# A change to a kernel

A Trainium2 kernel in Tile. Each change is traced through the code before it is run; then its result is given, and at the end why.

## The inputs

From the reference program:

~~~python
D_MODEL = 1024
BATCH = 1
SEQ = 1024
DEPTH = 2
GRID_W = 64
CHUNK = 128
Q_BLOCK = 128
D_A = D_MODEL // 2
H_A = 8
HD_A = D_A // H_A
D_B = D_MODEL // 2
HEAD_DIM = 64
H_B = D_B // HEAD_DIM
KV_HEADS = 2
Q_PER_KV = H_B // KV_HEADS
D_KV = KV_HEADS * HEAD_DIM
ROPE_AXIS_DIM = HEAD_DIM // 2
ROPE_THETA = 10000.0
EPS = 1e-6
SPLITS = (D_A, D_A, D_A, D_B, D_KV, D_KV, D_B)
D_IN = sum(SPLITS)
D_MIX = D_A + D_B
DEPTH_2 = 1
N_MIXERS = 4
NORM_EPS = 1e-6
GLA_HEADS = 4
GLA_DK = D_MODEL // 2
GLA_DV = D_MODEL
GLA_RANK = 16
GLA_TAU = 16.0
GLA_CHUNK = 64
GLA_IN = 2 * GLA_DK + 2 * GLA_DV + GLA_RANK
RWKV_HEAD = 64
RWKV_HEADS = D_MODEL // RWKV_HEAD
RWKV_DECAY_RANK = 64
RWKV_A_RANK = 64
RWKV_GATE_RANK = 128
RWKV_GN_EPS = 64e-5
RWKV_SHIFT_MIXES = 6
SB_HEADS = 16
SB_HEAD_DIM = D_MODEL // SB_HEADS
SB_BLOCK = 128
ML_HEADS = 4
ML_DK = D_MODEL // 2
ML_DV = D_MODEL
ML_CHUNK = 64
ML_IN = 2 * ML_DK + 2 * ML_DV + 2 * ML_HEADS
FFN_DIM = 2816
CONV_WIDTH = 3
def setup_inputs(seed=0):
    out = dict(first_inputs(seed))
    for name, value in second_inputs(seed + 1).items():
        if name != "x":
            out[name + "_2"] = value
    return out
def setup_inputs(seed=0):
    import zlib
    import numpy as np
    out = dict(_drawn_inputs(seed))
    spreads = {}
    factors = {'ln_a_b': 2.915,
     'q_norm_g': 8.0,
     'k_norm_g': 8.0,
     'l0_norm1_2': 3.939,
     'l0_gla_b_alpha_2': 3.648,
     'l0_gla_out_norm_2': 8.0,
     'l0_norm2_2': 6.1,
     'l0_ffn_conv_b_2': 6.28,
     'final_norm_2': 2.891}
    for name, (base, spread) in spreads.items():
        noise = np.random.default_rng([zlib.crc32(name.encode()), seed]).standard_normal(out[name].shape)
        drawn = base * np.exp(spread * noise) if base else spread * noise
        out[name] = jnp.asarray(drawn.astype(out[name].dtype))
    for name, factor in factors.items():
        out[name] = (out[name] * factor).astype(out[name].dtype)
    return out
~~~

## The kernel

This version passes the check below.

~~~python
from contextlib import ExitStack
import numpy as np
import concourse.bass as bass
import concourse.tile as tile
from concourse import mybir
F32 = mybir.dt.float32
F32R = mybir.dt.float32r
U32 = mybir.dt.uint32
AF = mybir.ActivationFunctionType
ALU = mybir.AluOpType
AX = mybir.AxisListType
PSUM = bass.MemoryType.PSUM
DRAM = bass.MemoryType.DRAM
EPS = 1e-6
NT = 8
KT = 8
FT = 22
N_WARM = 20
ALPHA, SB = 3, 1
FG, DEC = 3, 0
W5 = (87, 88, 91, 92, 93)
def build(tc, a):
    nc = tc.nc
    seq = [0]
    def T(pool, shape, tag, dt=F32, bufs=None):
        seq[0] += 1
        return pool.tile(shape, dt, tag=tag, name=f"{tag}_{seq[0]}", bufs=bufs)
    def opened(stack, name, side="left"):
        return stack.enter_context(tc.tile_pool(name=name, bufs=1, side=side, reuse_waits="tile"))
    def opened_psum(stack, name):
        return stack.enter_context(tc.tile_pool(name=name, bufs=1, space=PSUM, reuse_waits="tile"))
    def tt(out, in0, in1, op, eng=None):
        (eng or nc.vector).tensor_tensor(out=out, in0=in0, in1=in1, op=op)
    def stt(out, in0, scalar, in1, op0, op1):
        nc.vector.scalar_tensor_tensor(out=out, in0=in0, scalar=scalar, in1=in1, op0=op0, op1=op1)
    def mm(out, lhsT, rhs, start, stop):
        nc.tensor.matmul(out, lhsT, rhs, start=start, stop=stop)
    def act(out, in_, func, **kw):
        nc.scalar.activation(out=out, in_=in_, func=func, **kw)
    def load(out, in_):
        nc.sync.dma_start(out=out, in_=in_)
    def split(hi, lo, src, on_act=False):
        if on_act:
            nc.scalar.copy(hi, src)
        else:
            nc.vector.tensor_copy(hi, src)
        tt(lo, src, hi, ALU.subtract)
    top = ExitStack()
    top.enter_context(tc.manual_schedule(engines={mybir.EngineType.PE}))
    cst = opened(top, "cst")
    dram = top.enter_context(tc.tile_pool(name="dram", bufs=1, space=DRAM))
    ident = T(cst, [128, 128], "ident")
    load(ident, a["cst"][:, 0:128])
    identr = T(cst, [128, 128], "identr", F32R)
    nc.vector.tensor_copy(identr, ident)
    nhalf = T(cst, [128, 8], "nhalf")
    nc.vector.memset(nhalf, -0.5)
    def rstd_of(ss, n=1):
        v = T(cst, [128, n], f"ve{n}", bufs=4)
        nc.vector.tensor_scalar(out=v, in0=ss, scalar1=EPS, scalar2=None, op0=ALU.add)
        r = T(cst, [128, n], f"rs{n}", bufs=4)
        tt(r, v, nhalf[:, 0:n], ALU.pow, nc.gpsimd)
        return r
    def bcast(p, src, n, tag, bufs=1):
        t = T(p, [128, n], tag, bufs=bufs)
        load(t, src.broadcast_to([128, n]))
        return t
    xpool = opened(top, "xpool")
    def big(i, dt=F32R):
        return T(xpool, [128, 8192], f"X{i}", dt)
    def hT_half(i):
        return big(i).rearrange("p (s k t) -> p s k t", s=2, k=KT)
    class Weights:
        def __init__(self, names, p, p5, n5):
            self.p, self.p5, self.n5 = p, p5, n5
            self.chunks = [a[m][i] for m in names for i in range(a[m].shape[0])]
            self.done = []
            self.at = 0
        def get(self, n=1, ahead=4, on_act=False):
            i, self.at = self.at, self.at + n
            self.fill(ahead, on_act)
            return self.done[i:i + n]
        def fill(self, ahead, on_act=False):
            while len(self.done) < min(self.at + ahead, len(self.chunks)):
                i = len(self.done)
                raw = T(self.p, [128, 1024], "raw", bufs=2)
                load(raw, self.chunks[i])
                if i < 62 and (i - 62) % 8 > 2 or i in W5:
                    w = T(self.p5, [128, 2, 1024], "w5", F32R, bufs=5)
                else:
                    w = T(self.p, [128, 2, 1024], "w", F32R, bufs=3)
                split(w[:, 0], w[:, 1], raw, on_act)
                self.done.append(w)
    def to_T(src, dst, c0, ps_pool, n, k0=0):
        for j in range(0, n, 4):
            ps = T(ps_pool, [128, 4, 128], "tr", bufs=2)
            for k in range(4):
                nc.tensor.transpose(ps[:, k], src[:, (j + k) * 128:(j + k + 1) * 128], ident)
            split(dst[:, 0, k0 + j:k0 + j + 4, c0:c0 + 128],
                  dst[:, 1, k0 + j:k0 + j + 4, c0:c0 + 128], ps, on_act=True)
    def norm_scale(xt, xn, g, junk=None):
        ss = T(cst, [128, 1], "ss", bufs=4)
        act(xn if junk is None else junk, xt, AF.Square, scale=1.0 / 32, accum_out=ss)
        r = rstd_of(ss)
        stt(xn, xt, r, g, ALU.mult, ALU.mult)
    def steps3(ps, L, R, ks, first, last):
        for k in ks:
            mm(ps, L(k, 0), R(k, 0), k == first, False)
            mm(ps, L(k, 0), R(k, 1), False, False)
            mm(ps, L(k, 1), R(k, 0), False, k == last)
    def mm3(ps, L, R, n):
        steps3(ps, L, R, range(n), 0, n - 1)
    def stat(hT, t):
        h, c = hT[t // 4], (t % 4) * 128
        return lambda k, s: h[:, s, k, c:c + 128]
    def wcols(ws, ncol):
        per = 1024 // ncol
        v = [w.rearrange("p s (k c) -> p s k c", c=ncol) for w in ws]
        return lambda k, s: v[k // per][:, s, k % per, :]
    def tok(src, t):
        return src[t * 128:(t + 1) * 128, :]
    class Norms:
        def __init__(self, src, g, tile=None, ps_pool=None, ahead=2):
            self.src, self.g, self.tile, self.ps, self.ahead = src, g, tile, ps_pool, ahead
            self.raw, self.ready, self.at, self.hT = [], [], 0, []
        def fetch(self, xt=None):
            xt = self.tile("xt") if xt is None else xt
            load(xt, tok(self.src, len(self.raw)))
            self.raw.append(xt)
        def start(self, xn=None, junk=None):
            t = len(self.ready)
            if t < NT:
                if t == len(self.raw):
                    self.fetch()
                xn = self.tile("xn") if xn is None else xn
                norm_scale(self.raw[t], xn, self.g, junk)
                self.ready.append(xn)
        def turn(self, j):
            if self.at % 4 == 0 and j == 0:
                self.hT.append(hT_half(self.at // 4))
            t = self.at
            to_T(self.ready[t][:, 512 * j:], self.hT[t // 4], (t % 4) * 128, self.ps, 4, 4 * j)
            self.at += j
        def next(self):
            if self.at == NT:
                return
            while len(self.ready) < min(NT, self.at + self.ahead):
                self.start()
            self.turn(0)
            self.turn(1)
            self.start()
    x_cur = a["x"]
    sW = ExitStack()
    pW = opened(top, "pW")
    W = Weights(["w_in0", "w_out0", "w_in1", "w_out1", "gla_w_in", "gla_w_out", "w_up", "w_down"],
                pW, opened(sW, "pW5"), 94)
    g_pre = T(cst, [128, 1024], "gpre")
    norms = Norms(x_cur, g_pre)
    for l in range(2):
        sP = ExitStack()
        psL = opened_psum(sP, f"psA{l}")
        def tr(dt=F32):
            return T(psL, [128, 4, 128], "tr", dt, bufs=2)
        x_new = T(dram, [1024, 1024], f"x{l}")
        q_d = T(dram, [1024, 512], f"q{l}")
        y_d = T(dram, [1024, 512], f"y{l}")
        gb_d = T(dram, [512, 1024], f"gb{l}")
        sE = ExitStack()
        pE = opened(sE, f"pE{l}", "right")
        vn = [T(pE, [128, NT, 512], f"vn{s}", F32R) for s in range(2)]
        sN = ExitStack()
        pN = opened(sN, f"pN{l}", "right")
        norms.tile, norms.ps = lambda tag: T(pN, [128, 1024], tag, bufs=2), psL
        if l == 0:
            norms.fetch()
            load(g_pre, a["pre_g"][0:1, :].broadcast_to([128, 1024]))
            warm = tr()
            for _ in range(N_WARM):
                mm(warm[:, 0], ident, ident, True, True)
            norms.start()
            ws = W.get(4, 0, True)
            norms.start()
            norms.next()
        else:
            norms.start()
            norms.start()
            ws = W.get(4)
        hT = norms.hT
        lng = bcast(pE, a["ln_a_g"][l:l + 1, :], 512, "lng")
        lnb = bcast(pE, a["ln_a_b"][l:l + 1, :], 512, "lnb")
        sb = T(pE, [128, 8], "sb")
        load(sb, a["sb"][l])
        def token_block(ws, ncol, use, after=None, mid=None):
            for t in range(NT):
                ps = T(psL, [128, 512], "mm", bufs=6)[:, 0:ncol]
                for ks in (range(0, 4), range(4, KT)):
                    steps3(ps, stat(hT, t), wcols(ws, ncol), ks, 0, KT - 1)
                    if mid is not None and ks[0] == 0:
                        mid(t)
                use(t, ps)
                if after is not None:
                    after(t)
        def use_v(t, ps):
            st = T(pE, [128, 6], "bn", bufs=2)
            nc.vector.bn_stats(out=st, in_=ps)
            mv = T(pE, [128, 2], "mv", bufs=2)
            nc.vector.bn_aggr(out=mv, in_=st)
            r = rstd_of(mv[:, 1:2])
            v1 = T(pE, [128, 512], "t1", bufs=4)
            stt(v1, ps, mv[:, 0:1], lng, ALU.subtract, ALU.mult)
            stt(v1, v1, r, lnb, ALU.mult, ALU.add)
            split(vn[0][:, t], vn[1][:, t], v1, on_act=True)
        token_block(ws, 512, use_v, lambda t: t >= l and norms.next(), lambda t: l == t == 0 and norms.next())
        sN.close()
        sY = ExitStack()
        pY = opened(sY, f"pY{l}", "right")
        yA = T(pY, [128, NT, 512], "yA")
        wsT = W.get()[0]
        def spatial(h):
            ps = T(psL, [128, 512], "mm", bufs=6)
            mm3(ps, lambda k, s: wsT[:, s, h * 128:h * 128 + 128],
                lambda k, s: vn[s][:, :, h * 64:h * 64 + 64], 1)
            act(yA[:, :, h * 64:h * 64 + 64], ps.rearrange("p (c d) -> p c d", d=64),
                AF.Identity, bias=sb[:, h:h + 1])
        late = []
        def use_g(t, ps):
            th = T(pE, [128, 512], "t1", bufs=4)
            act(th, ps, AF.Tanh, scale=0.5)
            stt(th, th, 1.0, ps, ALU.add, ALU.mult)
            late.append((t, th))
            if t >= 2:
                while late:
                    i, x = late.pop(0)
                    stt(yA[:, i], x, 0.5, yA[:, i], ALU.mult, ALU.mult)
        def after_g(t):
            if t == 1:
                for h in range(8):
                    spatial(h)
        token_block(W.get(4), 512, use_g, after_g)
        def use_u(t, ps):
            tt(yA[:, t], ps, yA[:, t], ALU.mult)
            load(tok(y_d, t), yA[:, t])
        token_block(W.get(4), 512, use_u)
        sY.close()
        sE.close()
        sR = ExitStack()
        pR = opened(sR, f"pR{l}")
        Kst = T(pR, [128, 2, 2, 1024], "K", F32R)
        V = T(pR, [128, NT, 2, 192], "V", F32R)
        sT_ = ExitStack()
        pT = opened(sT_, f"pT{l}", "right")
        cs = T(cst, [128, 1024], "gpost").rearrange("p (j t d) -> p j t d", j=2, t=NT)
        load(cs, a["rope"])
        tab = T(pT, [128, 2, 2, NT, 64], "tab")
        for i, nm, sc in ((1, "k_norm_g", 1.0), (0, "q_norm_g", 0.125)):
            g = bcast(pT, a[nm][l:l + 1, :], 64, "g64")
            gsw = T(pT, [128, 64], "gsw")
            gv, sv = (x.rearrange("p (b u i) -> p b u i", u=2, i=16) for x in (g, gsw))
            for u in range(2):
                nc.vector.tensor_copy(sv[:, :, u], gv[:, :, 1 - u])
            for j, x in enumerate((g, gsw)):
                stt(tab[:, i, j], cs[:, j], sc, x.unsqueeze(1).broadcast_to([128, NT, 64]), ALU.mult, ALU.mult)
        def rope(dst, ps, n, i, t):
            sq = T(pT, [128, n * 64], f"sq{n}", bufs=n // 4 or 1)
            act(sq, ps, AF.Square, scale=0.125)
            hv = lambda x: x.rearrange("p (h d) -> p h d", d=64)
            s = T(pT, [128, n], f"s{n}", bufs=2)
            nc.vector.tensor_reduce(out=s, in_=hv(sq), axis=AX.X, op=ALU.add)
            r = rstd_of(s, n)
            qn = T(pT, [128, n * 64], f"qn{n}", bufs=2)
            tt(hv(qn), hv(ps), r.unsqueeze(2).broadcast_to([128, n, 64]), ALU.mult)
            tt(hv(dst), hv(qn), tab[:, i, 0, t].unsqueeze(1).broadcast_to([128, n, 64]), ALU.mult)
            w4 = lambda x: x.rearrange("p (h b u i) -> p h b u i", b=2, u=2, i=16)
            st4 = tab[:, i, 1, t].rearrange("p (b u i) -> p b u i", u=2, i=16)
            for u in range(2):
                tt(w4(sq)[:, :, :, u, :], w4(qn)[:, :, :, 1 - u, :],
                   st4[:, :, u, :].unsqueeze(1).broadcast_to([128, n, 2, 16]), ALU.mult, nc.gpsimd)
            tt(dst, dst, sq, ALU.add)
        kds = {}
        def use_kv(t, ps):
            vv = ps[:, 128:256].rearrange("p (v d) -> p v d", d=64)
            nc.scalar.copy(V[:, t, :, 0:64], vv)
            tt(V[:, t, :, 64:128], vv, V[:, t, :, 0:64], ALU.subtract)
            nc.scalar.copy(V[:, t, :, 128:192], V[:, t, :, 0:64])
            kr = T(pT, [128, 128], "kr")
            rope(kr, ps[:, 0:128], 2, 1, t)
            kd = kds[t] = T(pT, [128, 2, 128], "kd", F32R, bufs=3)
            split(kd[:, 0], kd[:, 1], kr)
        def turn_k(t):
            kd = kds.pop(t)
            pk = tr(F32R)[:, 0:2]
            for s in range(2):
                nc.tensor.transpose(pk[:, s], kd[:, s], identr)
            for v in range(2):
                for e in range(2):
                    nc.scalar.copy(Kst[64 * e:64 * e + 64, :, v, t * 128:t * 128 + 128], pk[64 * v:64 * v + 64])
        token_block(W.get(2), 256, use_kv, lambda t: turn_k(t - 2) if t >= 2 else None)
        qTs, qss = {}, {}
        def use_q(t, ps):
            qr = T(pT, [128, 512], "t1", bufs=2)
            rope(qr, ps, 8, 0, t)
            if t == 0:
                qss[0] = T(pT, [128, 8, 2, 64], "qs", F32R)
                split_q(0, qr)
            else:
                load(tok(q_d, t), qr)
        def split_q(qt, q):
            split(qss[qt][:, :, 0], qss[qt][:, :, 1], q.rearrange("p (h d) -> p h d", d=64))
        def prep_turn(g):
            qt, kv = divmod(g, 2)
            qT = qTs[g] = T(pR, [128, 4, 128], "qT", F32R, bufs=2)
            pq = tr(F32R)
            for k in range(4):
                nc.tensor.transpose(pq[:, k], qss[qt][:, 4 * kv + k].rearrange("p s d -> p (s d)"), identr)
            nc.scalar.copy(qT, pq)
        token_block(W.get(4), 512, use_q, lambda t: kds and turn_k(min(kds)))
        ws = W.get(4)
        def gate_b(u, ps, th):
            hf, j = 1 - u // 4, u % 4
            for k in range(0, KT, 2):
                steps3(ps, wcols(ws[j:j + 1], 128), lambda k, s: hT[hf][:, s, k, :], range(k, k + 2), 0, KT - 1)
                if k < KT - 2:
                    yield
            act(th, ps, AF.Tanh, scale=0.5)
            stt(th, th, 1.0, ps, ALU.add, ALU.mult)
            load(gb_d[j * 128:(j + 1) * 128, hf * 512:hf * 512 + 512], th)
            yield
        for u in range(6):
            for _ in gate_b(u, T(psL, [128, 512], "mm", bufs=6), T(pT, [128, 512], "t1", bufs=2)):
                pass
            if u in (1, 2):
                prep_turn(u - 1)
        sT_.close()
        sP.close()
        sB = ExitStack()
        psL = opened_psum(sB, f"psB{l}")
        pB = opened(sB, f"pB{l}", "right")
        pQ = opened(sB, f"pQ{l}", "right")
        g_post = bcast(cst, a["post_g"][l:l + 1, :], 1024, "gpost")
        g_pre = bcast(cst, a["pre_g"][1:2, :] if l == 0 else a["norm1"], 1024, "gpre")
        XB = big(1, F32).rearrange("p (u k) -> p u k", u=8)
        qf, ya = XB[:, 7, 0:512], XB[:, 7, 512:1024]
        count = [0, 0]
        Ps, gbs, pos, yTs = {}, {}, {}, {}
        def prep_load(qt):
            gbs[qt] = T(pB, [128, 4, 128], "gb", bufs=2)
            for j in (0, 2):
                load(gbs[qt][:, j:j + 2], gb_d[128 * j:128 * j + 256, qt * 128:qt * 128 + 128]
                     .rearrange("(j p) t -> p j t", p=128))
            if qt:
                load(qf, tok(q_d, qt))
                qss[qt] = T(pQ, [128, 8, 2, 64], "qs", F32R)
                split_q(qt, qf)
        def scores(g):
            qt, kv = divmod(g, 2)
            sm = T(pQ, [128, 4], "sm", bufs=3)
            P = {}
            for hh in (0, 2, 1, 3):
                ps = T(psL, [128, 1024], "S", bufs=2)
                for c in range(2):
                    for s in range(2):
                        mm(ps[:, 512 * c:512 * c + 512], qTs[g][:, hh],
                           Kst[:, s, kv, 512 * c:512 * c + 512], s == 0, s == 1)
                    if c == 0:
                        yield
                nm = T(pQ, [128, 1], "nm", bufs=4)
                nc.vector.reduce_max(out=nm, in_=ps, axis=AX.X, negate=True)
                P[hh] = XB[:, count[1] % 7]
                count[1] += 1
                act(P[hh], ps, AF.Exp, bias=nm, accum_out=sm[:, hh:hh + 1])
                if hh == 3:
                    ri = T(pQ, [128, 4], "ri", bufs=3)
                    nc.vector.reciprocal(ri, sm)
                    rb = T(pQ, [128, 4, 64], "rb")
                    nc.vector.tensor_copy(rb, ri.unsqueeze(2).broadcast_to([128, 4, 64]))
                    Ps[g] = P, rb
                yield
        def turn(g, u):
            qt, kv = divmod(g, 2)
            P, rb = Ps[g]
            pr, k2 = divmod(u, 4)
            ptr = tr().rearrange("p (k e) t -> p k e t", k=2)
            for k in range(2):
                for e in range(2):
                    kt = 2 * k2 + k
                    nc.tensor.transpose(ptr[:, k, e], P[pr + 2 * e][:, kt * 128:kt * 128 + 128], ident)
            PT = XA[:, count[0] % 8]
            count[0] += 1
            split(PT[:, 0], PT[:, 1], ptr, on_act=True)
            return PT
        def gate(g):
            qt, kv = divmod(g, 2)
            rb = Ps[g][1]
            pr_ = tr()[:, 0:2]
            for j in range(2):
                nc.tensor.transpose(pr_[:, j], rb[:, 2 * j:2 * j + 2].rearrange("p h d -> p (h d)"), ident)
            gr = gbs[qt][:, 2 * kv:2 * kv + 2]
            stt(gr, gr, 0.5, pr_, ALU.mult, ALU.mult)
        def attend(g, u, PT):
            qt, kv = divmod(g, 2)
            pr, k2 = divmod(u, 4)
            if k2 == 0:
                pos[pr] = T(psL, [128, 512], "po", bufs=1)[:, 0:256]
            po = pos[pr]
            for k in range(2):
                kt = 2 * k2 + k
                for s in range(2):
                    mm(po, V[:, kt, kv, pr * 64:pr * 64 + 128], PT[:, s, k].rearrange("p h t -> p (h t)"),
                       kt == 0 and s == 0, kt == 7 and s == 1)
            if k2 == 3:
                mine, other = slice(64 * pr, 64 * pr + 64), slice(64 - 64 * pr, 128 - 64 * pr)
                ol = T(pB, [128, 256], "ol")
                nc.scalar.copy(ol[mine], po[other])
                tt(ol[mine], po[mine], ol[mine], ALU.add)
                gr = gbs[qt][mine, 2 * kv:2 * kv + 2]
                tt(gr, ol[mine].rearrange("p (j t) -> p j t", j=2), gr, ALU.mult)
                if kv == 1 and pr == 1:
                    yb = yTs[qt, 1] = T(pB, [128, 2, 4, 128], "yb", F32R)
                    split(yb[:, 0], yb[:, 1], gbs.pop(qt), on_act=True)
        def turn_ya(qt):
            load(ya, tok(y_d, qt))
            yTs[qt, 0] = T(pB, [128, 2, 4, 128], "ya", F32R)
            to_T(ya, yTs[qt, 0], 0, psL, 4)
        def project(qt):
            xt = T(pB, [128, 1024], "xt")
            load(xt, tok(x_cur, qt))
            tmp = T(pB, [128, 1024], "tmp")
            ss = T(cst, [128, 2], "ss2", bufs=2)
            for c in range(2):
                ps = T(psL, [128, 512], "o", bufs=1)
                for k in range(KT):
                    steps3(ps, lambda k, s: yTs[qt, k // 4][:, s, k % 4, :], wcols(wo[4 * c:4 * c + 4], 512),
                           [k], 0, KT - 1)
                    if k < KT - 1:
                        yield
                sl = slice(512 * c, 512 * c + 512)
                act(tmp[:, sl], ps, AF.Square, scale=1.0 / 32, accum_out=ss[:, c:c + 1])
                tt(tmp[:, sl], ps, g_post[:, sl], ALU.mult)
                if c == 1:
                    s = T(cst, [128, 1], "ss", bufs=4)
                    tt(s, ss[:, 0:1], ss[:, 1:2], ALU.add)
                    r = rstd_of(s)
                    stt(xt, tmp, r, xt, ALU.mult, ALU.add)
                    load(tok(x_new, qt), xt)
                yield
        wo = W.get(8, 0)
        units = [gate_b(6, T(psL, [128, 512], "o", bufs=1), T(pB, [128, 1024], "xt")[:, 0:512]),
                 gate_b(7, T(psL, [128, 512], "po", bufs=1), T(pB, [128, 1024], "tmp")[:, 0:512])]
        for i, _ in enumerate(scores(0)):
            next(units[i // 4])
        XA = big(0).rearrange("p (u s k h t) -> p u s k h t", u=8, s=2, k=2, h=2)
        prep_load(0)
        norms = Norms(x_new, g_pre, ps_pool=psL)
        lag, queue, stepped = [], [], [None]
        def step(*ks):
            if queue and stepped[0] != (g, u) and queue[0][1] % 8 in ks:
                next(queue[0][0])
                stepped[0] = g, u
                queue[0][1] += 1
                if queue[0][1] == 16:
                    queue.pop(0)
        for g in range(2 * NT):
            qt, kv = divmod(g, 2)
            nxt = scores(g + 1) if g + 1 < 2 * NT else iter(())
            if kv == 0 and qt + 1 < NT:
                prep_load(qt + 1)
            if g == 2 * NT - 1:
                W.fill(FG, True)
            for u in range(8):
                if kv == 0 and u == 2 and qt > 0:
                    queue.append([project(qt - 1), 0])
                PT = turn(g, u)
                next(nxt, None)
                if u == 2:
                    gate(g)
                if u == 5 and g + 2 < 2 * NT:
                    prep_turn(g + 2)
                step(1, 2, 3, 4, 5, 6, 7)
                if kv == 1 and u == 7:
                    turn_ya(qt)
                lag.append((g, u, PT))
                if len(lag) > 3:
                    attend(*lag.pop(0))
                step(0)
                if g == 2 * NT - 1 and u in (1, 3, 5):
                    i = u // 2 + 1
                    norms.fetch(XB[:, i])
                    norms.start(XB[:, i], XB[:, 3 if i < 3 else 4])
        queue.append([project(NT - 1), 0])
        while lag:
            attend(*lag.pop(0))
        for p, n in queue:
            for i in range(n, 16):
                if p is queue[-1][0]:
                    for j in {0: (0, 1, 0), 2: (1,), 4: (0,), 6: (1,)}.get(i, ()):
                        norms.turn(j)
                next(p)
        sB.close()
        sR.close()
        x_cur = x_new
    x_new = T(dram, [1024, 1024], "xg")
    y_d = T(dram, [1024, 1024], "yg")
    sH = ExitStack()
    pY = opened(sH, "pY", "right")
    yTs = {0: [T(pY, [128, 2, 4, 128], f"yT{j}", F32R) for j in range(2)]}
    sG = ExitStack()
    pG = opened(sG, "pG", "right")
    pG4 = opened(sG, "pG4", "right")
    psG = opened_psum(sG, "psG")
    aT = T(pG, [128, 1024], "aT", F32R)
    wup = T(pG, [128, 512], "wup", F32R)
    mask = T(pG, [128, 128], "mask")
    load(mask, a["cst"][:, 128:256])
    cols = T(pG, [128, 3], "cols")
    load(cols, a["cst"][:, 256:259])
    fresh = T(pG, [128, 512], "fresh")
    nc.gpsimd.memset(fresh, 1.0)
    nc.gpsimd.memset(fresh.rearrange("p (c i) -> p c i", i=64)[:, :, 0:1], 0.0)
    was = T(pG, [128, 8, 128], "kk", F32R)
    def f4(dt=F32):
        return T(pG4, [128, NT, 128], "f4", dt, bufs=5)
    def pair():
        return T(W.p5, [128, 2, 1024], "w5", F32R, bufs=5)
    def f3(ps, L, R, start=True, stop=True):
        mm(ps, L[0], R[0], start, False)
        mm(ps, L[0], R[1], False, False)
        mm(ps, L[1], R[0], False, stop)
    norms.tile, norms.ps = lambda tag: f4().rearrange("p t i -> p (t i)"), psG
    norms.start()
    norms.start()
    on = bcast(cst, a["gla_out_norm"], 1024, "gpost")
    def gmm(n=512):
        return T(psG, [128, 512], "mm", bufs=2)[:, 0:n]
    def split_alpha():
        wal = f4()
        load(wal, a["w_alpha_down"])
        nc.vector.tensor_copy(was, wal)
        w4, r4 = (x.rearrange("p k (b u i) -> p k b u i", u=2, i=16) for x in (was, wal))
        tt(w4[:, :, :, 1], r4[:, :, :, 1], w4[:, :, :, 0], ALU.subtract)
        wu = f4().rearrange("p t i -> p (t i)")[:, 0:512]
        load(wu, a["w_alpha_up"])
        nc.vector.tensor_copy(wup, wu)
        nc.vector.tensor_scalar(out=wu, in0=wu, scalar1=cols[:, 0:1], scalar2=None, op0=ALU.mult)
        stt(wup, wup, cols[:, 1:2], wu, ALU.mult, ALU.add)
    def alpha_low():
        for hf in range(2):
            ps = gmm()
            for k in range(KT):
                for s in range(2):
                    mm(ps, was[:, k], hT[hf][:, s, k, :], k == 0 and s == 0, k == KT - 1 and s == 1)
            sl = aT[:, hf * 512:hf * 512 + 512]
            act(sl, ps, AF.Identity, bias=cols[:, 2:3])
            tt(sl[64:96], ps[64:96], sl[64:96], ALU.subtract)
    ch = lambda x: x.rearrange("p t (c i) -> p t c i", c=2)
    def decays(h):
        z = T(psG, [128, NT, 128], "big")
        flat = lambda x: x.rearrange("p t i -> p (t i)")
        bl = T(pG, [128, NT, 1], "bl")
        bs, ep, en = f4(), f4(), f4()
        parts = [slice(4 * hf, 4 * hf + 4) for hf in range(2)]
        for hf, ts_ in enumerate(parts):
            mm(flat(z[:, ts_]), wup[:, h * 128:h * 128 + 128], aT[:, hf * 512:hf * 512 + 512], True, True)
        for ts_ in parts:
            b = bs[:, ts_]
            act(b, z[:, ts_], AF.Abs)
            act(b, b, AF.Exp, scale=-1.0)
            act(b, b, AF.Ln, bias=1.0)
            stt(b, z[:, ts_], 0.0, b, ALU.min, ALU.subtract)
            nc.vector.tensor_tensor_scan(flat(b), fresh, flat(b), 0.0, ALU.mult, ALU.add)
            nc.vector.tensor_copy(bl[:, ts_], b[:, :, 63:64])
            tt(b[:, :, 0:64], b[:, :, 0:64], bl[:, ts_].broadcast_to([128, 4, 64]), ALU.subtract)
        for ts_ in parts:
            act(en[:, ts_], bs[:, ts_], AF.Exp, scale=-1.0 / 16)
            act(ep[:, ts_], bs[:, ts_], AF.Exp, scale=1.0 / 16)
        act(bl, bl, AF.Exp, scale=1.0 / 16)
        gd = T(pG, [128, NT - 1, 1], "gd")
        tt(gd, bl[:, 1:NT], ep[:, 0:NT - 1, 127:128], ALU.mult)
        return ep, en, gd
    def chunks(h, v, rs, kT, sT, qq, gd):
        S = Sp = None
        for t in range(NT):
            if t < NT - 1:
                pk = T(psG, [128, 512], "tr", bufs=2)[:, 0:256]
                f3(pk, kT(t), v(t))
            po = T(psG, [128, 512], "po", bufs=2)[:, 0:256]
            f3(po, sT(t), v(t), True, S is None)
            if S is not None:
                f3(po, qq(t), Sp, False, True)
            if t < NT - 1:
                Sn = T(pG, [128, 256], "S", bufs=2)
                if S is None:
                    nc.scalar.copy(Sn, pk)
                else:
                    stt(Sn, S, gd[:, t], pk, ALU.mult, ALU.add)
                S = Sn
                Sp = [T(pG, [128, 256], f"S{i}", F32R, bufs=SB) for i in range(2)]
                split(Sp[0], Sp[1], S, on_act=True)
            ss = T(cst, [128, 1], "ss", bufs=4)
            y = T(pG, [128, 256], "y", bufs=2)
            act(y, po, AF.Square, scale=1.0 / 16, accum_out=ss)
            r = rstd_of(ss)
            stt(y, po, r, on[:, h * 256:h * 256 + 256], ALU.mult, ALU.mult)
            stt(y, y, 0.5, rs[t], ALU.mult, ALU.mult)
            load(y_d[t * 128:t * 128 + 128, h * 256:h * 256 + 256], y)
            yield
    ws = W.get(2, 1)
    hT = norms.hT
    for h in range(4):
        if h:
            ws = W.get(2, 1)
        vs = [pair().rearrange("p s (t c) -> p s t c", t=4) for _ in range(2)]
        def of(x):
            return lambda t: [x[:, s, 128 * t:128 * t + 128] for s in range(2)]
        def v(t):
            return [vs[t // 4][:, s, t % 4] for s in range(2)]
        for t in range(NT):
            if h == 0 and t == 6:
                alpha_low()
            ps = gmm(256)
            for half in range(2):
                steps3(ps, stat(hT, t), wcols(ws, 256), range(4 * half, 4 * half + 4), 0, KT - 1)
                if half == 0 and (t == 6 if h == 0 else t == DEC):
                    dec = decays(h)
            split(*v(t), ps, on_act=True)
            if h == 0:
                if t:
                    norms.next()
                if t == ALPHA:
                    split_alpha()
        ep, en, gd = dec
        kk = T(pG, [128, NT, 128], "kk")
        ke = f4()
        ws = W.get(1, 2)
        for hf in range(2):
            ps = gmm().rearrange("p (t i) -> p t i", t=4)
            mm3(ps.rearrange("p t i -> p (t i)"), wcols(ws, 128), lambda k, s: hT[hf][:, s, k, :], KT)
            ts_ = slice(4 * hf, 4 * hf + 4)
            tt(kk[:, ts_], ps, en[:, ts_], ALU.mult)
            n = 4 - hf
            ts_ = slice(4 * hf, 4 * hf + n)
            tt(ke[:, ts_], kk[:, ts_], gd[:, ts_].broadcast_to([128, n, 128]), ALU.mult)
        qq = T(cst, [128, 1024], "gpre").rearrange("p (t i) -> p t i", t=NT)
        qp, kp = pair(), pair()
        halves = lambda x: x.rearrange("p s (t i) -> p s t i", t=NT)
        ws = W.get(1, 2)
        for hf in range(2):
            ps = gmm().rearrange("p (t i) -> p t i", t=4)
            mm3(ps.rearrange("p t i -> p (t i)"), wcols(ws, 128), lambda k, s: hT[hf][:, s, k, :], KT)
            ts_ = slice(4 * hf, 4 * hf + 4)
            stt(qq[:, ts_], ps, 128.0 ** -0.5, ep[:, ts_], ALU.mult, ALU.mult)
            split(halves(qp)[:, 0, ts_], halves(qp)[:, 1, ts_], qq[:, ts_], on_act=True)
            n = 4 - hf
            pt = T(psG, [128, 4, 128], "tr", bufs=2)[:, 0:n]
            for k in range(n):
                nc.tensor.transpose(pt[:, k], ke[:, 4 * hf + k], ident)
            ts_ = slice(4 * hf, 4 * hf + n)
            split(halves(kp)[:, 0, ts_], halves(kp)[:, 1, ts_], pt, on_act=True)
        rs = []
        sT = f4()
        nc.gpsimd.memset(sT, 0.0)
        sp = T(pG, [128, 2, 1024], "sp", F32R)
        run = chunks(h, v, rs, of(kp), of(sp), of(qp), gd)
        ws = W.get(2, 3 if h == 3 else 1)
        for t in range(NT):
            ps = gmm(256)
            for half in range(2):
                steps3(ps, stat(hT, t), wcols(ws, 256), range(4 * half, 4 * half + 4), 0, KT - 1)
                if half == 0 and t >= 6:
                    next(run)
            r_ = T(pG, [128, 256], "rs", bufs=3)
            rs.append(r_)
            act(r_, ps, AF.Tanh, scale=0.5)
            stt(r_, r_, 1.0, ps, ALU.add, ALU.mult)
            if t == 0:
                sc = T(psG, [128, NT, 128], "big")
                for i in range(NT):
                    mm(sc[:, i], kk[:, i], qq[:, i], True, True)
                nc.vector.copy_predicated(sT, mask.bitcast(U32).unsqueeze(1).broadcast_to([128, NT, 128]), sc)
                split(halves(sp)[:, 0], halves(sp)[:, 1], sT, on_act=True)
            elif t > 1:
                next(run)
            if h == 3 and t == 4:
                y0 = f4().rearrange("p t i -> p (t i)")
                load(y0, tok(y_d, 0))
            elif h == 3 and t > 5:
                to_T(y0[:, 512 * (t - 6):], yTs[0][t - 6], 0, psG, 4)
    sG.close()
    pH = opened(sH, "pH", "right")
    psH = opened_psum(sH, "psH")
    g_pre = bcast(cst, a["norm2"], 1024, "gpre")
    hT = [hT_half(0), hT_half(1)]
    wo = W.get(8, 0)
    def turn_y(t):
        y = yrs.pop(t)
        yTs[t] = [T(pH, [128, 2, 4, 128], f"yT{j}", F32R, bufs=2) for j in range(2)]
        for j in range(2):
            to_T(y[:, 512 * j:], yTs[t][j], 0, psH, 4)
            yield
    def turn_x(t):
        xn = T(pH, [128, 1024], "xn", bufs=3)
        norm_scale(xts.pop(t), xn, g_pre)
        for j in (0, 4):
            to_T(xn[:, 128 * j:], hT[t // 4], (t % 4) * 128, psH, 4, j)
            yield
    xts, yrs = {}, {}
    for t in range(NT):
        for i in range(max(t, 1), min(t + 2, NT - 1) + 1):
            if i not in yTs and i not in yrs:
                yrs[i] = T(pH, [128, 1024], "yr", bufs=2)
                nc.scalar.dma_start(out=yrs[i], in_=tok(y_d, i))
        ty = turn_y(t + 1) if t + 1 < NT else iter(())
        tx = turn_x(t - 1) if t else iter(())
        xt = xts[t] = T(pH, [128, 1024], "xt", bufs=3)
        load(xt, tok(x_cur, t))
        for c in range(2):
            ps = T(psH, [128, 512], "mm", bufs=4)
            for half in range(2):
                steps3(ps, lambda k, s: yTs[t][k // 4][:, s, k % 4, :], wcols(wo[4 * c:4 * c + 4], 512),
                       range(4 * half, 4 * half + 4), 0, KT - 1)
                for step in ((), (tx,), (ty, tx), (ty,))[2 * c + half]:
                    next(step, None)
            sl = slice(512 * c, 512 * c + 512)
            tt(xt[:, sl], xt[:, sl], ps, ALU.add)
            if t == NT - 1 and c == 0:
                W.fill(3)
        load(tok(x_new, t), xt)
    xn = T(cst, [128, 1024], "gpost")
    norm_scale(xts[NT - 1], xn, g_pre)
    sH.close()
    sW.close()
    x_cur = x_new
    sF = ExitStack()
    pF = opened(sF, "pF", "right")
    gs = T(pF, [128, FT, 1024], "gs")
    cw = T(pF, [128, 2 * FT, 3], "cw")
    load(cw, a["conv_w"])
    cb = T(pF, [128, 2 * FT], "cb")
    load(cb, a["conv_b"])
    sU = ExitStack()
    pU = opened(sU, "pU", "right")
    psU = opened_psum(sU, "psU")
    cv = {}
    def up_mm(ps, w, hf):
        mm3(ps[:, 512 * hf:512 * hf + 512], w, lambda k, s: hT[hf][:, s, k, :], KT)
    def up_use(n, ps):
        i, g = divmod(n, 2)
        j = i + FT * g
        c = cv[g] = T(pU, [128, 1024], f"c{g}")
        act(c, ps, AF.Identity, scale=cw[:, j, 2:3], bias=cb[:, j:j + 1])
        stt(c[:, 1:], ps[:, :1023], cw[:, j, 1:2], c[:, 1:], ALU.mult, ALU.add)
        stt(c[:, 2:], ps[:, :1022], cw[:, j, 0:1], c[:, 2:], ALU.mult, ALU.add)
        if g == 1:
            th = T(pU, [128, 1024], "th")
            act(th, cv[0], AF.Tanh, scale=0.5)
            stt(th, th, 1.0, cv[0], ALU.add, ALU.mult)
            stt(gs[:, i], th, 0.5, cv[1], ALU.mult, ALU.mult)
    def gsplit(n):
        gT = gX[:, n % 4]
        split(gT[:, 0], gT[:, 1], gs[:, n % FT])
        return gT
    first = [(wcols(W.get(1, 2), 128), T(psU, [128, 1024], "u", bufs=3)) for _ in range(3)]
    for hf in range(2):
        for n, (w, ps) in enumerate(first):
            up_mm(ps, w, hf)
            if hf == 0 and n == 1:
                to_T(xn, hT[1], 384, psU, KT)
            if hf == 1:
                up_use(n, ps)
    for n in range(3, 2 * FT):
        w = wcols(W.get(1, 2), 128)
        ps = T(psU, [128, 1024], "u", bufs=3)
        up_mm(ps, w, 0)
        if n == 2 * FT - 1:
            gX = big(0).rearrange("p (u s k) -> p u s k", u=4, s=2)
            gTs = [gsplit(k) for k in range(2)]
        up_mm(ps, w, 1)
        up_use(n, ps)
    sU.close()
    sD = ExitStack()
    pD = opened(sD, "pD", "right")
    psD = opened_psum(sD, "psD")
    acc = big(1, F32).rearrange("p (t c) -> p t c", t=NT)
    load(acc, x_cur.rearrange("(t p) c -> p t c", p=128))
    gf = bcast(cst, a["final_norm"], 1024, "gpre")
    n = 0
    last = 4
    ssd = T(pD, [128, 2, NT], "ssd")
    def finish(t):
        ss = T(cst, [128, 1], "ss", bufs=4)
        tt(ss, ssd[:, 0, t:t + 1], ssd[:, 1, t:t + 1], ALU.add)
        r = rstd_of(ss)
        stt(acc[:, t], acc[:, t], r, gf, ALU.mult, ALU.mult)
        load(tok(a["out"], t), acc[:, t])
    for c in range(2):
        ps = [T(psD, [128, 512], "d", bufs=8) for t in range(NT)]
        gT, ww = {}, {}
        def down(t, ks):
            steps3(ps[t], lambda k, s: gT[k][:, s, t * 128:t * 128 + 128], lambda k, s: ww[k][:, s], ks, 0, FT - 1)
        for kt in range(0, FT, 2):
            w = W.get(1, 2, True)[0].rearrange("p s (k c) -> p s k c", k=2)
            for k in range(2):
                ww[kt + k] = w[:, :, k]
                gT[kt + k] = gTs.pop(0) if gTs else gsplit(n)
                n += 1
            if c == 0 or kt < FT - last:
                for t in (6, 7, 4, 5, 0, 1, 2, 3):
                    down(t, range(kt, kt + 2))
        if c == 1:
            tail = ExitStack()
            tail.enter_context(tc.manual_schedule(engines={mybir.EngineType.DVE, mybir.EngineType.Activation}))
        for t in range(NT):
            if c == 1:
                down(t, range(FT - last, FT))
            sl = acc[:, t, 512 * c:512 * c + 512]
            tt(sl, sl, ps[t], ALU.add)
            act(T(pD, [128, 512], "sq", bufs=2), sl, AF.Square, scale=1.0 / 32, accum_out=ssd[:, c, t:t + 1])
            if c == 1 and t:
                finish(t - 1)
    finish(NT - 1)
    tail.close()
    sD.close()
    sF.close()
    top.close()
def _rope_tables():
    inv = np.float32(10000.0) ** (-np.arange(0, 32, 2, dtype=np.float32) / np.float32(32))
    s = np.arange(1024)
    row, col = (s // 64).astype(np.float32), (s % 64).astype(np.float32)
    ar, ac = row[:, None] * inv[None, :], col[:, None] * inv[None, :]
    cos = np.concatenate([np.cos(ar), np.cos(ar), np.cos(ac), np.cos(ac)], 1)
    sin = np.concatenate([-np.sin(ar), np.sin(ar), -np.sin(ac), np.sin(ac)], 1)
    t = np.stack([cos, sin]).astype(np.float32).reshape(2, 8, 128, 64)
    return np.ascontiguousarray(t.transpose(2, 0, 1, 3))
def _constants():
    i = np.arange(128)
    low = (i == 33) | (i >= 96)
    cols = np.stack([low, 1 - 2 * low, (i >= 32) & (i < 64)], 1)
    return np.concatenate([np.eye(128), i[:, None] <= i[None, :], cols], 1).astype(np.float32)
def _cols(w, n):
    k, c = w.shape[0] // 128, w.shape[1] // n
    per = 1024 // n
    return w.reshape(k // per, per, 128, c, n).transpose(3, 0, 2, 1, 4).reshape(c * (k // per), 128, 1024)
def pack(inputs):
    f = {k: np.asarray(v) for k, v in inputs.items()
         if not k.startswith(("l1_", "l2_", "l3_"))}
    d = {"x": f["x"][0], "cst": _constants(), "rope": _rope_tables()}
    for n in ("pre_g", "post_g", "ln_a_g", "ln_a_b", "q_norm_g", "k_norm_g"):
        d[n] = f[n]
    d["sb"] = f["spatial_b"].transpose(0, 2, 1)
    for l in range(2):
        w = f["w_in"][l]
        u, v, g, q, k, vv, gb = np.split(w, [512, 1024, 1536, 2048, 2176, 2304], axis=1)
        ws = f["spatial_w"][l].transpose(2, 0, 1).reshape(1, 128, 1024)
        d[f"w_in{l}"] = np.concatenate([_cols(v, 512), ws, _cols(g, 512), _cols(u, 512),
                                        _cols(w[:, 2048:2304], 256), _cols(q, 512), _cols(gb, 128)])
        d[f"w_out{l}"] = _cols(f["w_out"][l], 512)
    w = f["l0_gla_w_in_2"]
    parts = []
    for h in range(4):
        parts += [_cols(w[:, 1024 + 256 * h:1280 + 256 * h], 256), _cols(w[:, 512 + 128 * h:640 + 128 * h], 128),
                  _cols(w[:, 128 * h:128 * h + 128], 128), _cols(w[:, 2048 + 256 * h:2304 + 256 * h], 256)]
    d["gla_w_in"] = np.concatenate(parts)
    down = w[:, 3072:3088].reshape(8, 128, 16).transpose(1, 0, 2)
    no = np.zeros((128, 8, 32), np.float32)
    d["w_alpha_down"] = np.concatenate([down, down, no, down, down, down, down], 2)
    up, bias = f["l0_gla_w_alpha_up_2"], f["l0_gla_b_alpha_2"][None]
    d["w_alpha_up"] = np.concatenate([up, up, bias, bias, np.zeros((30, 512), np.float32), up, up, up, up])
    d["gla_out_norm"] = f["l0_gla_out_norm_2"][None]
    d["gla_w_out"] = _cols(f["l0_gla_w_out_2"], 512)
    d["norm1"], d["norm2"] = f["l0_norm1_2"][None], f["l0_norm2_2"][None]
    up = f["l0_ffn_w_up_2"]
    c = _cols(up, 128)
    d["w_up"] = np.stack([c[:FT], c[FT:]], 1).reshape(2 * FT, 128, 1024)
    d["conv_w"] = f["l0_ffn_conv_w_2"].reshape(3, 2 * FT, 128).transpose(2, 1, 0)
    d["conv_b"] = f["l0_ffn_conv_b_2"].reshape(2 * FT, 128).transpose(1, 0)
    d["w_down"] = _cols(f["l0_ffn_w_down_2"], 512)
    d["final_norm"] = f["final_norm_2"][None]
    return {k: np.ascontiguousarray(v) for k, v in d.items()}
def kernel(**inputs):
    import concourse.bacc as _bacc
    from concourse.bass_utils import run_bass_kernel_spmd as _run
    nc = _bacc.Bacc("TRN2", target_bir_lowering=False, num_devices=1)
    arrays = pack(inputs)
    aps = {k: nc.dram_tensor(k, v.shape, mybir.dt.from_np(v.dtype), kind="ExternalInput").ap()
           for k, v in arrays.items()}
    aps["out"] = nc.dram_tensor("out", (1024, 1024), F32, kind="ExternalOutput").ap()
    with tile.TileContext(nc) as tc:
        build(tc, aps)
    r = _run(nc, [arrays], core_ids=[0])
    return r.results[0]["out"][None]
~~~

## The check

Each version is built for the chip and then run in the instruction-level simulator with its race detector on. The run must end, and the outputs must be finite and agree with the reference within bounds. A version can fail by a data race, a semaphore race, a deadlock, NaN or inf, wrong values, a read of memory that it has not written, or a refusal by the build. The simulator fills memory that was never written with NaN and refuses most reads of bytes that still belong to an earlier tile. Tile gives a tile its slot at its first write; tiles of one tag take their slots in the order in which the code first writes them, while other ready work may be reordered; a deadlock over slots is found when the kernel is built.

## Change 1, to the kernel above

~~~diff
--- before.py
+++ after.py
@@ -16,8 +16,9 @@
 KT = 8
 FT = 22
 N_WARM = 20
-ALPHA, SB = 3, 1
-FG, DEC = 3, 0
+ALPHA, SB = 4, 1
+FG, DEC = 2, 0
+HP, MID = 0, 7
 W5 = (87, 88, 91, 92, 93)
 def build(tc, a):
     nc = tc.nc
@@ -529,8 +530,8 @@
     norms.start()
     norms.start()
     on = bcast(cst, a["gla_out_norm"], 1024, "gpost")
-    def gmm(n=512):
-        return T(psG, [128, 512], "mm", bufs=2)[:, 0:n]
+    def gmm(n=512, tag="mm"):
+        return T(psG, [128, 512], tag, bufs=2)[:, 0:n]
     def split_alpha():
         wal = f4()
         load(wal, a["w_alpha_down"])
@@ -560,17 +561,17 @@
         parts = [slice(4 * hf, 4 * hf + 4) for hf in range(2)]
         for hf, ts_ in enumerate(parts):
             mm(flat(z[:, ts_]), wup[:, h * 128:h * 128 + 128], aT[:, hf * 512:hf * 512 + 512], True, True)
+        act(bs, z, AF.Abs)
+        act(bs, bs, AF.Exp, scale=-1.0)
+        act(bs, bs, AF.Ln, bias=1.0)
         for ts_ in parts:
             b = bs[:, ts_]
-            act(b, z[:, ts_], AF.Abs)
-            act(b, b, AF.Exp, scale=-1.0)
-            act(b, b, AF.Ln, bias=1.0)
             stt(b, z[:, ts_], 0.0, b, ALU.min, ALU.subtract)
             nc.vector.tensor_tensor_scan(flat(b), fresh, flat(b), 0.0, ALU.mult, ALU.add)
             nc.vector.tensor_copy(bl[:, ts_], b[:, :, 63:64])
             tt(b[:, :, 0:64], b[:, :, 0:64], bl[:, ts_].broadcast_to([128, 4, 64]), ALU.subtract)
+            act(en[:, ts_], b, AF.Exp, scale=-1.0 / 16)
         for ts_ in parts:
-            act(en[:, ts_], bs[:, ts_], AF.Exp, scale=-1.0 / 16)
             act(ep[:, ts_], bs[:, ts_], AF.Exp, scale=1.0 / 16)
         act(bl, bl, AF.Exp, scale=1.0 / 16)
         gd = T(pG, [128, NT - 1, 1], "gd")
@@ -587,14 +588,15 @@
             if S is not None:
                 f3(po, qq(t), Sp, False, True)
             if t < NT - 1:
-                Sn = T(pG, [128, 256], "S", bufs=2)
-                if S is None:
-                    nc.scalar.copy(Sn, pk)
-                else:
-                    stt(Sn, S, gd[:, t], pk, ALU.mult, ALU.add)
-                S = Sn
-                Sp = [T(pG, [128, 256], f"S{i}", F32R, bufs=SB) for i in range(2)]
-                split(Sp[0], Sp[1], S, on_act=True)
+                with tc.high_priority(HP):
+                    Sn = T(pG, [128, 256], "S", bufs=2)
+                    if S is None:
+                        nc.scalar.copy(Sn, pk)
+                    else:
+                        stt(Sn, S, gd[:, t], pk, ALU.mult, ALU.add)
+                    S = Sn
+                    Sp = [T(pG, [128, 256], f"S{i}", F32R, bufs=SB) for i in range(2)]
+                    split(Sp[0], Sp[1], S, on_act=True)
             ss = T(cst, [128, 1], "ss", bufs=4)
             y = T(pG, [128, 256], "y", bufs=2)
             act(y, po, AF.Square, scale=1.0 / 16, accum_out=ss)
@@ -616,7 +618,7 @@
         for t in range(NT):
             if h == 0 and t == 6:
                 alpha_low()
-            ps = gmm(256)
+            ps = gmm(256, ("mm", "po")[t % 2])
             for half in range(2):
                 steps3(ps, stat(hT, t), wcols(ws, 256), range(4 * half, 4 * half + 4), 0, KT - 1)
                 if half == 0 and (t == 6 if h == 0 else t == DEC):
@@ -639,6 +641,16 @@
             n = 4 - hf
             ts_ = slice(4 * hf, 4 * hf + n)
             tt(ke[:, ts_], kk[:, ts_], gd[:, ts_].broadcast_to([128, n, 128]), ALU.mult)
+        sT = f4()
+        nc.gpsimd.memset(sT, 0.0)
+        sp = T(pG, [128, 2, 1024], "sp", F32R)
+        sc = T(psG, [128, NT, 128], "big")
+        def score(hf):
+            ts_ = slice(4 * hf, 4 * hf + 4)
+            for i in range(4 * hf, 4 * hf + 4):
+                mm(sc[:, i], kk[:, i], qq[:, i], True, True)
+            nc.vector.copy_predicated(sT[:, ts_], mask.bitcast(U32).unsqueeze(1).broadcast_to([128, 4, 128]), sc[:, ts_])
+            split(halves(sp)[:, 0, ts_], halves(sp)[:, 1, ts_], sT[:, ts_], on_act=True)
         qq = T(cst, [128, 1024], "gpre").rearrange("p (t i) -> p t i", t=NT)
         qp, kp = pair(), pair()
         halves = lambda x: x.rearrange("p s (t i) -> p s t i", t=NT)
@@ -647,6 +659,8 @@
             ps = gmm().rearrange("p (t i) -> p t i", t=4)
             mm3(ps.rearrange("p t i -> p (t i)"), wcols(ws, 128), lambda k, s: hT[hf][:, s, k, :], KT)
             ts_ = slice(4 * hf, 4 * hf + 4)
+            if hf == 1:
+                score(0)
             stt(qq[:, ts_], ps, 128.0 ** -0.5, ep[:, ts_], ALU.mult, ALU.mult)
             split(halves(qp)[:, 0, ts_], halves(qp)[:, 1, ts_], qq[:, ts_], on_act=True)
             n = 4 - hf
@@ -656,28 +670,22 @@
             ts_ = slice(4 * hf, 4 * hf + n)
             split(halves(kp)[:, 0, ts_], halves(kp)[:, 1, ts_], pt, on_act=True)
         rs = []
-        sT = f4()
-        nc.gpsimd.memset(sT, 0.0)
-        sp = T(pG, [128, 2, 1024], "sp", F32R)
         run = chunks(h, v, rs, of(kp), of(sp), of(qp), gd)
         ws = W.get(2, 3 if h == 3 else 1)
         for t in range(NT):
             ps = gmm(256)
             for half in range(2):
                 steps3(ps, stat(hT, t), wcols(ws, 256), range(4 * half, 4 * half + 4), 0, KT - 1)
-                if half == 0 and t >= 6:
-                    next(run)
+                if half == 0:
+                    if t == 0:
+                        score(1)
+                    elif t >= MID:
+                        next(run)
             r_ = T(pG, [128, 256], "rs", bufs=3)
             rs.append(r_)
             act(r_, ps, AF.Tanh, scale=0.5)
             stt(r_, r_, 1.0, ps, ALU.add, ALU.mult)
-            if t == 0:
-                sc = T(psG, [128, NT, 128], "big")
-                for i in range(NT):
-                    mm(sc[:, i], kk[:, i], qq[:, i], True, True)
-                nc.vector.copy_predicated(sT, mask.bitcast(U32).unsqueeze(1).broadcast_to([128, NT, 128]), sc)
-                split(halves(sp)[:, 0], halves(sp)[:, 1], sT, on_act=True)
-            elif t > 1:
+            if t >= MID - 6 + 1:
                 next(run)
             if h == 3 and t == 4:
                 y0 = f4().rearrange("p t i -> p (t i)")
~~~

### Trace

1. The diff in order.
 - Constants: `ALPHA` 3→4, `FG` 3→2, new `HP, MID = 0, 7`.
 - `gmm` gains a `tag`, and the v projection alternates PSUM tags "mm" and "po".
 - `decays`: Abs, Exp and Ln run over all of `bs` and `z` (two banks). The `en` Exp moves into the first parts loop.
 - `chunks`: the S update and its split sit under `tc.high_priority(HP)`.
 - `sT`, its memset, `sp` and `sc` ("f4", "sp", "big") are made earlier. `score(hf)` replaces the single score block and is called at q half 1 and at r-loop t == 0.
 - r loop: the conditions for `next(run)` become `t >= MID` mid-tile and `t >= MID - 6 + 1` after the tile.

2. `FG = 2`. Each layer packs 4+1+4+4+2+4+4 = 23 input chunks plus 8 output chunks, so two layers give 62. `W.fill(2, True)` loads chunks 62 and 63. `W.get(2, 1)` then moves `at` to 64 and fills up to 65, adding chunk 64. All three take tag "w" with bufs=3. The get returns 62 and 63, both present. Closed by `while len(self.done) < min(self.at + ahead, ...)`.

3. `ALPHA = 4`. Are `was` and `wup` written before their readers? `split_alpha()` runs at the end of t = 4, `alpha_low()` at the start of t = 6, and `decays(0)` halfway through t = 6. The norm turns before GLA reach `at` = 3, from the table (0,1,0),(1),(0),(1). The calls at t = 1..5 then turn tiles 3..7. The last xt/xn pair starts at t = 3, so `wal` and `wu` are first written after it. The "f4" order is xt7, xn7, wal, wu, bs, en, ep, and xn7 is turned at t = 5, ahead of `bs`. The slots come free without a cycle. Closed.

4. "po" in the v projection. psG holds mm 2 + tr 2 + po 2 + big 2 = 8 banks, and both users ask for [128, 512] with bufs=2, so there is no growth. The first chunk of the same head writes its `po` after v is split out. The next head's t = 1 needs a "po" slot freed by Square and stt of older chunks, which depend on earlier PE work only. No cycle.

5. `decays`. `act(bs, z, AF.Abs)` reads [128, 8, 128] fp32, two banks, after both matmuls in program order. Is a ScalarE read over two banks legal? The Trainium skill's advanced details page says trn2 allows one instruction to read multiple PSUM banks, and `scores` already reduces a 1024-wide PSUM tile. `en[:, ts_]` is written after `b` is final, and `ep` still reads final `bs`. `bl` is read in `tt` before its own Exp. Each value is the one computed before.

6. `score`. `halves` and `qq` are closure names, bound before the first call `if hf == 1: score(0)`. At that call `kk` is complete and `qq[:, 0:4]` comes from hf = 0. `score(1)` at t == 0 reads `qq[:, 4:8]` from hf = 1. Mask, output and data are all [128, 4, 128]. `sT` is fully zeroed before the predicated copy. `sc[:, 0:4]` lies in one bank and `sc[:, 4:8]` in the next, each with its own start matmuls, so neither half clears the other's bits. "f4" holds bs, en, ep, ke, sT: five of five, and `z` is dead before `sc` takes "big". `sp` is complete at t = 0, and the first chunk is at t = 2. Closed.

7. `tc.high_priority(HP)` with 0: its definition is not printed, so nothing rests on it. The body under it is unchanged; `Sn`, `Sp` and the split follow the same dependencies. PE is under manual schedule, and no PE instruction lies inside.

8. The drive of `run`. `chunks` has `for t in range(NT)` with one `yield` per trip, so eight `next` calls are needed to emit eight chunks; the load into `y_d` precedes each yield. The old count: mid-tile at t = 6, 7 gives two; `elif t > 1` at t = 2..7 gives six; total eight.
 The new count by hand:
 - t = 0: `score(1)` mid-tile; after the tile 0 >= 2 is false. None.
 - t = 1: `1 >= 7` false, `1 >= 2` false. None.
 - t = 2: after the tile, chunk 0. rs0..rs2 exist.
 - t = 3, 4, 5: chunks 1, 2, 3.
 - t = 6: mid-tile `6 >= 7` is false; after the tile, chunk 4.
 - t = 7: mid-tile, chunk 5; after the tile, chunk 6.
 The total is seven. Is there another place that drains `run`? The printed h loop has no later `next(run)`, and `run` is rebound at the next head. Chunk 7 is never emitted, for any of the four heads.

9. What does chunk 7 owe? `load(y_d[t * 128:t * 128 + 128, h * 256:h * 256 + 256], y)` with t = 7 is rows 896..1023. With all heads short, all 1024 columns of those rows lack a writer. `y_d` is the fresh DRAM tile `T(dram, [1024, 1024], "yg")`; no older tile's data stands there and no other line writes it. No error arises in Python, because an unfinished generator is simply dropped.

10. Who reads the rows? In the output projection, at t = 5 the range `max(t, 1)..min(t + 2, NT - 1)` reaches i = 7, and `nc.scalar.dma_start(out=yrs[i], in_=tok(y_d, i))` reads rows 896..1023. The simulator has NaN there. `turn_y(7)` transposes and splits it, the matmuls add it to `xt`, and `xts[7]` goes to `x_new` and the norm. The DMA of unwritten bytes comes first, and NaN in the last 128 tokens follows from it.

11. Does the missing chunk stop the build earlier? `rs` has bufs=3: at t = 3, rs3 needs rs0, whose reader chunk 0 was emitted at t = 2. At t = 7, rs7 needs rs4, read by chunk 4 at t = 6. rs7 has no chunk reader but is used by its own stt, and is released after it. `y0` at h == 3 reads rows 0..127, written by chunk 0 of all heads. No earlier deadlock.

12. Weighing. The score split, slots, banks and weight ring close. The one fault is certain on every schedule: `MID = 7` yields (8 − 7) + (8 − 2) = 7 steps for 8 chunks. The forecast is a read of never-written DRAM rows in `yg`. The same fault could instead be reported as the NaN it carries (E), but the read itself is met first.

Verdict before the run: it reads memory that it has not written, or goes out of bounds (chance of passing: 3 in 100).

### Result

The version produced NaN or inf.

~~~text
NonfiniteError: yg_1793_10598 has 131072 nan elements, 100%
~~~

## Trying a fix

Steps 8 to 10 already found this fault. The 131072 NaN elements of `yg_1793_10598` are 128 rows times 1024 columns, exactly the rows of chunk 7 over all four heads; the 100% fits a row tile with no writer. The repair has to supply the eighth `next(run)` while keeping `MID = 7`.

~~~diff
--- before.py
+++ after.py
@@ -686,5 +686,5 @@
             act(r_, ps, AF.Tanh, scale=0.5)
             stt(r_, r_, 1.0, ps, ALU.add, ALU.mult)
-            if t >= MID - 6 + 1:
+            if t >= NT - MID:
                 next(run)
             if h == 3 and t == 4:
~~~

With `NT - MID` = 1 the tail calls run at t = 1..7 and the middle call at t = 7: 7 + 1 = 8 chunks. Chunk 0 now comes at t = 1, after `score(1)` has completed `sp` and with `rs[0]` present; chunk 6 finds `rs[6]`, chunk 7 finds `rs[7]`. No tile or PSUM bank is added. What remains is a fault in the moved scores or the two-bank reads that the NaN stopped short of showing; by the trace those close. Chance of passing: 91 in 100.

The patched version passed the check.

The pass confirms that the missing eighth step was the whole failure under this check; the patched version was not run on a chip. The patch cures the fault: chunk 7 is now computed and stored, with `MID = 7` kept. Nothing of the change is given up; chunks 0 to 4 are each emitted one tile earlier than in the failing version, and chunks 5 and 6 half a tile earlier. A `next(run)` after the r loop would also have supplied the step.

## Why change 1 failed

A generator does only the work up to the last `yield` it is driven to, and dropping it unfinished raises no error. That is how Python generators work, and the code has one `yield` per chunk; the stated NaN fill of unwritten memory turns the omission into a failure. Before the change, guards at t >= 6 and t > 1 made the sum eight.

A chip would be harmed too: by the code, no instruction computes those rows, so the last 128 tokens would be built from leftover HBM bytes. Not run.

The trace in hindsight. The cause was right, and the message names `yg`, the tensor whose read was foreseen. It is reported as nonfinite data rather than as an unwritten read, the alternative that step 12 set second; the forecast of step 12 that the read would be reported first, and the verdict drawn from it, were wrong.

Step 8 decided it by counting the calls, and steps 9 and 10 followed the gap to its rows and its reader.

Step 7 met `tc.high_priority`, whose definition is not printed, and correctly put no weight on it. The patched version passes with `HP = 0`, so that call builds and does no harm under this check. It also keeps `ALPHA = 4`, `FG = 2`, the "po" alternation, the two-bank reads and `score`, so the doubts of steps 2 to 6 settle for the check only.

To carry over. When guards that advance a generator are rewritten, add up the calls over the whole loop and compare the sum with its number of yields. A dropped last step raises no Python error and leaves its output rows unwritten.
